# A change to a kernel

A Trainium2 kernel in raw Bass. Each change is traced through the code before it is run; then its result is given, and at the end why.

## The inputs

From the reference program:

~~~python
D_MODEL = 2048
BATCH = 1
SEQ = 512
DEPTH = 2
GRID_W = 64
CTX_LEN = 256
D_MIX = D_MODEL
D_CONV = D_MIX // 4
D_ATTN = D_MIX // 2
D_POOL = D_MIX // 4
N_HEADS = 8
V_DIM = D_ATTN // N_HEADS
QK_DIM = V_DIM // 2
ATTN_SCALE = QK_DIM ** -0.5
Q_BLOCK = 128
CONV_W = 3
POOL_WINDOWS = (2, 4, 8, 16)
N_POOL_GROUPS = 4
POOL_GROUP = D_POOL // N_POOL_GROUPS
ROPE_THETA = 10000.0
LN_EPS = 1e-5
RMS_EPS = 1e-5
DEEPNORM_ALPHA = (2 * DEPTH) ** 0.25
DEEPNORM_BETA = (8 * DEPTH) ** -0.25
SPLIT_SIZES = (D_CONV, D_CONV, D_CONV, D_CONV, D_ATTN, D_ATTN, D_ATTN, D_ATTN, D_POOL, D_POOL)
SPLIT_POINTS = tuple(int(s) for s in np.cumsum(SPLIT_SIZES)[:-1])
D_IN = sum(SPLIT_SIZES)
ATT_K_OFF = 4 * D_CONV + D_ATTN
ATT_V_END = 4 * D_CONV + 3 * D_ATTN
DEPTH_2 = 1
D_MIX_2 = D_MODEL
HEAD_DIM = 64
D_ATTN_2 = D_MIX_2 // 2
D_CONV_2 = D_MIX_2 - D_ATTN_2
N_Q_HEADS = D_ATTN_2 // HEAD_DIM
N_KV_HEADS = 4
GQA_GROUP = N_Q_HEADS // N_KV_HEADS
D_KV = N_KV_HEADS * HEAD_DIM
def setup_inputs(seed=0):
    out = dict(first_inputs(seed))
    for name, value in second_inputs(seed + 1).items():
        if name != "x":
            out[name + "_2"] = value
    return out
def setup_inputs(seed=0):
    import zlib
    import numpy as np
    out = dict(_drawn_inputs(seed))
    spreads = {}
    factors = {'ctx': 4.619,
     'b_mod': 6.473,
     'lam_q1': 8.0,
     'lam_k1': 8.0,
     'lam_q2': 8.0,
     'lam_k2': 8.0,
     'subln_g': 52.34,
     'pool_scale': 58.128,
     'sinks_2': 21.111,
     'rel_bias_2': 3.016}
    for name, (base, spread) in spreads.items():
        noise = np.random.default_rng([zlib.crc32(name.encode()), seed]).standard_normal(out[name].shape)
        drawn = base * np.exp(spread * noise) if base else spread * noise
        out[name] = __import__('jax').numpy.asarray(drawn.astype(out[name].dtype))
    for name, factor in factors.items():
        out[name] = (out[name] * factor).astype(out[name].dtype)
    return out
~~~

## The kernel

This version passes the check below. Parts that the changes do not touch are left out, as marked.

~~~python
import math
from contextlib import ExitStack
import numpy as np
import concourse.bass as bass
from concourse import mybir
F32 = mybir.dt.float32
F32R = mybir.dt.float32r
BF16 = mybir.dt.bfloat16
ALU = mybir.AluOpType
ACT = mybir.ActivationFunctionType
AX_X = mybir.AxisListType.X
P = 128
D = 2048
KT = D // P
SEQ, CTX = 512, 256
# ... lines 16 to 18 left out
PAD = max(WINDOWS) // 2
# ... lines 20 to 24 left out
BLOCK = 128
NEG = -3.0e38
MC = 512
MOD_KT = 2
MOD_TILES = KT // MOD_KT
MOD_COLS = MC // P
# ... lines 31 to 57 left out
M0_SLOTS = 4
# ... lines 59 to 69 left out
MOD_PARTS = 2 * MOD_TILES
MOD_LAYER = (0, 0, 1, 1, 2)
FIRST_OUT = {"c": [*range(11), 12, 13, 14, 11, 15], "a": [*range(11), 12, 13, 14, 15, 11]}
class At:
    def __init__(self, c, k=0, i=0):
        if isinstance(i, int):
            c, k, i = c + k * i, 0, 0
        self.c, self.k, self.i = c, k, i
    def __add__(self, n):
        return At(self.c + n, self.k, self.i)
    def __sub__(self, n):
        return self + -n
    @property
    def odd(self):
        assert self.k % 2 == 0
        return self.c % 2
    @property
    def half(self):
        assert self.k % 2 == 0
        return At(self.c // 2, self.k // 2, self.i)
    def times(self, n):
        return At(self.c * n, self.k * n, self.i)
    @property
    def val(self):
        return self.i * self.k + self.c if self.k else self.c
def build(nc, A, out):
    with ExitStack() as ctx:
        def sb(name, cols, dt=F32, rows=P):
# ... lines 98 to 101 left out
        def sem(name, credit=0):
            s = ctx.enter_context(nc.semaphore(name))
            credits[id(s)] = credit
            return s
# ... lines 106 to 112 left out
        xy = sb("xy", KT * SEQ)
# ... lines 114 to 117 left out
        ev = [sb(f"ev{n}", SEQ) for n in range(4)]
        evt = sb("evt", SEQ)
        work = sb("work", 4608)
        qb = sb("qb", SEQ)
        kb = sb("kb", CTX + 384)
        with nc.sbuf_tensor("c_ctx_row", [P, D], F32) as c_ctx_row:
# ... lines 124 to 129 left out
        modc = sb("modc", 5 * 48)
        csil = sb("csil", 48)
        ident = sb("ident", P)
        ones = sb("ones", P)
        edge = sb("edge", 4 * 16)
        lam = sb("lam", 2 * 8)
        sink = sb("sink", 16)
        small = sb("small", 32)
        msum = sb("msum", 2 * MOD_PARTS)
# ... lines 139 to 141 left out
        S = psum("S", 2048)
# ... lines 143 to 147 left out
        bias_row = kb[0:16, CTX:CTX + 384]
        mslot = (mraw[:, 0:MOD_KT * MC], mraw[:, MOD_KT * MC:])
        csil0 = rope[:, 0:KT * 32]
        mod0_sums, mod0_cols = misc, pv
        x_quarters = tuple(t.rearrange("p (k t) -> p k t", t=SEQ) for t in (gates[:, 0:4 * SEQ], c_ctx_row[:, 0:4 * SEQ]))
# ... lines 153 to 165 left out
        TOKENS = (slice(0, SEQ // 2), slice(SEQ // 2, SEQ))
# ... lines 167 to 180 left out
        y_pool_d = dram("y_pool_d", (P, 4, SEQ))
        m0_landed = [sem(f"m0_landed{n}") for n in range(4)]
        m0_used = sem("m0_used")
        m0_row = sem("m0_row")
# ... lines 185 to 191 stand in the diff
        u_evac = sem("u_evac")
        y_pre = sem("y_pre")
        y_pool_st = sem("y_pool_st")
        y_pool_ld = sem("y_pool_ld")
# ... lines 196 to 215 left out
        consts = sem("consts")
        rope_land = sem("rope_land")
        late_consts = sem("late_consts")
        setup_act = sem("setup_act")
        setup_dve = sem("setup_dve")
        setup_pe = sem("setup_pe")
# ... lines 222 to 291 left out
        def shown(s, n):
            n = (n if isinstance(n, At) else At(n)) + credits[id(s)]
            assert n.c > 0 or n.k, "a wait for nothing"
            return n.val
        def grant(eng, *sems):
            for s in sems:
                eng.sem_inc(s, credits[id(s)])
        def vec(name, c=0, n=1):
            a = VEC_AT[name]
            return vecs[:, bass.ds(c + a, n)]
# ... lines 302 to 318 left out
        UPPER = KT * CTX
# ... lines 320 to 323 left out
        def early_place(q):
            at = UPPER * (q % 2)
# ... lines 326 to 372 left out
        def _(sp):
            def load(j, src):
                sp.wait_ge(lo_done, shown(lo_done, (j - 1).times(2)))
                sp.dma_start(raw[:, j.odd * D:(j.odd + 1) * D], src).then_inc(raw_landed[j.odd], 16)
            def stream(phase, w, t0):
# ... lines 378 to 380 left out
                        load(j_at(phase, i, p), w[bass.ds(i * tiles + (t0 + p), 1)])
                if n_iter == 1:
                    body(0)
# ... lines 384 to 404 stand in the diff
                s = e % M0_SLOTS
                if e >= M0_SLOTS:
                    sp.wait_ge(m0_used, shown(m0_used, e - M0_SLOTS + 1))
                sp.dma_start(xy[:, s * D:(s + 1) * D], A["wm0"][e:e + 1]).then_inc(m0_landed[s], 16)
# ... lines 409 to 412 left out
            loop(sp, 1, N_CONV, cconv)
# ... lines 414 to 423 left out
            at = 0
# ... lines 425 to 429 left out
            for h, first, last, done, n in ((0, 0, 8, x_ready, x_at + 8), (0, 8, KT, pool_out, KT - POOL_FIRST),
# ... lines 431 to 434 left out
                sp.wait_ge(done, shown(done, n))
                if done is pool_out:
                    sp.wait_ge(x_ready, shown(x_ready, x_at + POOL_FIRST))
                sp.dma_start(out[:, first:last, TOKENS[h]], xy3[:, first:last, TOKENS[h]]).then_inc(out_st, 16)
            sp.wait_ge(out_st, shown(out_st, 6 * 16))
        @block.gpsimd
        def _(pool):
            def mods(phase, i, tiles=range(MOD_TILES), per=MOD_TILES):
                sets, col = MOD_OF[phase]
                first = (3 * D // MC * MOD_LAYER[sets[0]] + col // MOD_COLS - 2 * D // MC) * MOD_TILES
                for t in tiles:
                    m = At(CHUNK0[phase] * MOD_TILES + t, per, i)
                    pool.wait_ge(mod_used, shown(mod_used, m - 1))
                    pool.sem_inc(pool_step, 1)
                    pool.dma_start(mraw[:, m.odd * MOD_KT * MC:(m.odd + 1) * MOD_KT * MC],
                                   A["wm"][bass.ds(i * per + (first + t), 1)]).then_inc(mraw_landed[m.odd], 16)
            def store_bias(n):
                pool.dma_start(bias_d[2 * n * P * 384:2 * (n + 1) * P * 384].rearrange("(h q n) -> h q n", q=P, n=384),
                               bias_row[2 * n:2 * (n + 1), :].unsqueeze(1).broadcast_to([2, P, 384])).then_inc(bias_st, 16)
            def head_step(c):
                def load_v(i, waits=True):
                    l = PASS[c] - 1
                    if waits:
                        pool.wait_ge(pv_done, shown(pv_done, At(8 * PASS[c], 1, i)))
                        pool.sem_inc(pool_step, 1)
                    pool.dma_start(vtok[:, SEQ:SEQ + CTX], v_ctx[l][bass.ds(i, 1)]).then_inc(v_ld, 16)
                def step(i, attn=True, attn2=True):
                    if c == "c":
                        mods("chead", i, range(MOD_TILES // 4), MOD_TILES // 4)
                    else:
                        mods(c + "head", i, range(2))
                        if attn:
                            pool.wait_ge(qk_ready, shown(qk_ready, At(8 * PASS[c], 1, i)))
                            pool.sem_inc(pool_step, 1)
                        pool.dma_start(k_raw, k_ctx[PASS[c] - 1][bass.ds(i, 1)]).then_inc(k_ld, 16)
                        mods(c + "head", i, range(2, MOD_TILES))
                    if c == "c":
                        pool.wait_ge(qk_ready, shown(qk_ready, At(1, 1, i)))
                        pool.sem_inc(pool_step, 1)
                        pool.dma_start(k_ctx[0][bass.ds(i, 1)], kb[:, 0:CTX]).then_inc(k_st, 16)
                        pool.wait_ge(vt_evac, shown(vt_evac, At(1, 1, i)))
                        pool.sem_inc(pool_step, 1)
                        pool.dma_start(v_ctx[0][bass.ds(i, 1)], vtok[:, 0:CTX]).then_inc(v_st, 16)
                        return
                    if attn:
                        load_v(i - 1, waits=attn2)
# ... lines 481 to 487 stand in the diff
                    load_v(N_HEADS - 1)
                    for n in range(N_HEADS - 2, N_HEADS):
                        store_bias(n)
# ... lines 491 to 494 left out
            def pool_weights(l):
                pool.dma_start(work[:, POOLW:POOLW + 512], A["pool_w"][l]).then_inc(pool_w_land, 16)
            def residual(c, phase, x):
                T = TOK.get(c, SEQ)
                def body(i, begun=False):
                    for p in range(4):
# ... lines 501 to 507 left out
                        pool.sem_inc(pool_step, 1)
                        pool.dma_start((qb, kb)[p % 2][:, 0:T],
                                       x[:, bass.ds(i * 4 + p, 1), :]).then_inc(xin_land[p % 2], 16)
                        if phase == "cout":
                            k = i * 4 + p
                            if k < KT // 2:
                                pool.dma_start(early_x(k), A["xT"][:, k]).then_inc(early_x_land, 16)
                            else:
                                pool.dma_start(late_x(k), A["xT"][:, k]).then_inc(x_land, 16)
# ... lines 517 to 519 left out
                elif phase == "aout":
# ... lines 521 to 523 left out
                    loop(pool, 0, 4, body)
            def store(c, dst, count):
                pool.wait_ge(x_ready, shown(x_ready, count))
                pool.dma_start(dst, xy3 if c != "c" else xy[:, KT * CTX:].rearrange("p (k t) -> p k t", t=CTX))\
# ... lines 528 to 534 stand in the diff
                pool.dma_start(dst, src).then_inc(consts, 16)
            pool.dma_start(edge[:], A["edge"]).then_inc(late_consts, 16)
            def c_row(v):
                for h in range(2):
                    row = csil_d[v:v + 1, P // 2 * h:P // 2 * (h + 1), :].rearrange("o p k -> (o p k)")
                    pool.dma_start(c_rows[v][h], row.partition_broadcast(P)).then_inc(c_land, 16)
            pool.wait_ge(setup_dve, shown(setup_dve, 1))
# ... lines 542 to 550 left out
            pool.dma_start(rope, A["rope"]).then_inc(rope_land, 16)
# ... lines 552 to 571 left out
            pool.dma_start(work[:, 0:KT * CTX].rearrange("p (k t) -> p k t", t=CTX), c1_d).then_inc(x_land, 16)
            pool.wait_ge(bias_st, shown(bias_st, 16 * N_HEADS))
            residual("a", "aout", A["xT"])
            def kv1_store(i):
                pool.wait_ge(acc_free, shown(acc_free, a_at("kv1", i, 1) + 1))
                pool.sem_inc(pool_step, 1)
                pool.dma_start(k_ctx[1][bass.ds(i, 1)], kb[:, 0:CTX]).then_inc(k_st, 16)
                pool.wait_ge(vt_evac, shown(vt_evac, At(VT0["kv1"] + 1, 1, i)))
                pool.sem_inc(pool_step, 1)
# ... lines 581 to 602 left out
            def biases(i):
                pool.wait_ge(b_used, shown(b_used, At(0, 1, i)))
                pool.sem_inc(pool_step, 1)
                for e in range(2):
                    rows = bass.AP(bias_d.tensor, i * (2 * P * 384) + (e * P * 384 + BLOCK - 1), [[383, P], [1, 256]])
                    pool.dma_start(ev[1][:, 256 * e:256 * e + 256], rows).then_inc(b_ld, 16)
# ... lines 609 to 625 left out
        def _(act):
            def f(out, in_, func=ACT.Copy, **kw):
                return nc.scalar.activation(out, in_, func, **kw)
# ... lines 629 to 643 left out
            def modulate_pair(c, src, T, scale, bias, i, normed=None, to=whole):
                for s in range(2):
# ... lines 646 to 651 left out
                    f(inputs(c, h_hi, k), src(k), ACT.Identity, scale=scale(k), bias=bias(k)).then_inc(hhi_done, 1)
# ... lines 653 to 922 left out
            def inverse_deviation(c, to=t2):
# ... lines 924 to 926 left out
                f(to[:], t2[:], ACT.Exp, scale=-0.5).then_inc(ln_sd, 1)
            def squares_to_add(c, T, g, base=0):
                to = norm_buffers(c)[3]
                act.wait_ge(sq_added, shown(sq_added, At(D_AT[c], 4, g)))
                for n in range(4):
                    act.wait_ge(d_ready, shown(d_ready, At(D_AT[c] + n + 1, 4, g)))
                    f(to[n][:, 0:T], part(c, base + g * 4 + n, T), ACT.Square).then_inc(sq_ready, 1)
            def deviation(c, T, count):
# ... lines 935 to 939 left out
                f(var[:, 0:T], var[:, 0:T], ACT.Exp, scale=-0.5).then_inc(ln_sd, 1)
            def norm_affine(c, T, layer, first=0, last=KT):
                def body(i):
                    act.wait_ge(n_ready, shown(n_ready, At(LN_AT[c] + 1, 1, i)))
                    f(part(c, i, T), part(c, i, T), ACT.Identity, scale=vec(f"ln_g{layer}", i),
                      bias=vec(f"ln_b{layer}", i)).then_inc(x_ready, 1)
                loop(act, first, last, body)
# ... lines 947 to 978 stand in the diff
            mod0_row(2)
            hi(At(2))
            early_high(2)
            mod0_row(3)
            hi(At(3))
            mod0_row(4)
            early_high(3)
            mod0_row(5)
            hi(j_at("cconv", 0, 0))
            context_quarter(0)
            mod0_row(6)
            context_quarter(1)
            act.wait_ge(u_ctx_ready, shown(u_ctx_ready, 1))
            act.wait_ge(m0_used, shown(m0_used, M0_STEPS - M0_SLOTS + 1))
# ... lines 993 to 1000 left out
            for g in range(4):
                f(u_padded(True)[:, g, PAD:PAD + SEQ], S[:, SEQ * g:SEQ * (g + 1)]).then_inc(u_evac, 1)
# ... lines 1003 to 1066 left out
            def first_taps(c, done):
                act.wait_ge(conv_done, shown(conv_done, done + CONV0["glu"]))
                f(tile(xy, c + 8, SEQ), work[:, 0:SEQ], ACT.Identity, scale=vec("dw", c * TAPS), bias=vec("dw_b", c))
                f(t2[:], work[:, 1:1 + SEQ], scale=vec("dw", c * TAPS + 1)).then_inc(taps_begun, 1)
# ... lines 1071 to 1129 left out
            def attn2(i, proj=True, attn=True, silu=False, gate=True):
                for p in range(2):
# ... lines 1132 to 1154 left out
                    if attn and p == 1:
                        for e in range(2):
                            act.wait_ge(t2_done, shown(t2_done, At(e - 1, 2, i)))
                            f(s2[e][:, P:1024], S[:, 1024 * e + P:1024 * (e + 1)]).then_inc(t2_evac, 1)
# ... lines 1159 to 1174 left out
            def pw(i):
                for t in range(2):
                    j = j_at("pw", i, t)
                    hi(j + 1)
                    for s in range(2):
# ... lines 1180 to 1187 left out
                        f(ev[s][:], acc[a.odd][:, :], ACT.Identity,
                          bias=vec("b_pw", i * 4 + m)).then_inc(acc_free, 1)
                for s in range(4):
                    f(tile(h_hi, i * 4 + s, SEQ), tile(xy, i * 4 + s, SEQ)).then_inc(hhi_done, 1)
# ... lines 1192 to 1197 left out
            for k in (6, 7):
                act.wait_ge(old_ready, shown(old_ready, 8 * ST_NO["g"] + k + 1))
                act.wait_ge(ssq_added, shown(ssq_added, 16 * ST_NO["g"] + k + 3))
                f(ev[(k + 6) % 4][:], tile(xy, k, SEQ), ACT.Square).then_inc(ssq_ready, 1)
            def new_square(h, m):
# ... lines 1203 to 1205 left out
                f(ev[n % 4][:, TOKENS[h]], tile(xy, 14 + m, SEQ)[:, TOKENS[h]], ACT.Square).then_inc(ssq_ready, 1)
            def last_inverse(h):
# ... lines 1208 to 1212 left out
                f(last_dev[h], t2[:, TOKENS[h]], ACT.Exp, scale=-0.5).then_inc(ln_sd, 1)
            def last_affine(h, first, last):
                for k in range(first, last):
                    x = tile(xy, k, SEQ)[:, TOKENS[h]]
                    act.wait_ge(n_ready, shown(n_ready, LN_AT["g"] + KT * h + k + 1))
                    f(x, x, ACT.Identity, scale=vec("ln_g2", k), bias=vec("ln_b2", k)).then_inc(x_ready, 1)
# ... lines 1219 to 1227 left out
        def _(pe):
            mm = nc.tensor.matmul
# ... lines 1230 to 1246 left out
            UPPER_FIRST = [*range(KT // 2, KT), *range(KT // 2)]
            def weight_tile(j, a, T, h, first=False, beside=None, at=0, beside_n=3, ks=range(KT)):
                pe.wait_ge(acc_free, shown(acc_free, a - 1))
                product(acc[a.odd][:, 0:T], j, ks, split_before=h if first else None,
                        beside=beside, at=at, beside_n=beside_n).then_inc(tile_done, 1)
# ... lines 1252 to 1271 left out
                        pair_block(o, j_at("cconv", 0, 0), H_AT["c.h"], t, k)
            def early_block(q, t, n, of_x):
                j = At(q)
                if n == 0 and t % 2 == 0:
# ... lines 1276 to 1281 stand in the diff
                begins, ends = (q, n) == (0, 0), (q, n) == (3, 3)
                if not of_x:
                    begins = begins and t % 2 == 0
                mm(o, w_hi[:, w], h_hi[:, x], start=begins, stop=False, skip_group_check=not of_x)
                mm(o, w_hi[:, w], h_lo[:, x], start=False, stop=False, skip_group_check=not of_x)
                last = mm(o, w_lo[:, w], h_hi[:, x], start=False, stop=ends, skip_group_check=not of_x)
                if n == 3 and of_x == (q == 3) and t == 1:
                    last.then_inc(half_done, 1)
                if n == 3 and of_x == (q == 3) and t == 3:
                    last.then_inc(tile_done, 1)
                if ends and not of_x and t == 3:
                    last.then_inc(u_ctx_ready, 1)
            def first_pair(j, a, T, h, at=0, beside=None):
# ... lines 1295 to 1297 left out
                def block(t, k):
                    pair_block(o, j, h, t, k, at)
# ... lines 1300 to 1304 left out
                        if beside is not None:
                            beside()
                    if k >= lag:
                        block(1, k - lag)
# ... lines 1309 to 1328 stand in the diff
                pe.wait_ge(box_ready, shown(box_ready, n + 1))
                if n == 0:
                    pe.wait_ge(pool_w_land, shown(pool_w_land, 16))
                    pe.wait_ge(u_evac, shown(u_evac, 6))
# ... lines 1333 to 1336 left out
                mm(early_mix[:, 0:T], work[:, POOLW + P * g:POOLW + P * (g + 1)], early_d[:, 0:T],
# ... lines 1338 to 1360 left out
            def heads(c):
# ... lines 1362 to 1408 left out
                def mean_squares(i, osq):
                    pe.wait_ge(osq_done, shown(osq_done, At(h0, 1, i)))
                    mm(misc[:, 0:T], ones[:], osq[:, 0:T], start=True, stop=True).then_inc(ms_done, 1)
                def ctx_step(i, attn=True, norm=True):
                    for p in range(4):
                        early = isinstance(i, int) and i < 4 and p == 3
# ... lines 1415 to 1445 left out
                def step(i, proj=True, attn=True, norm=True, norm2=True):
# ... lines 1447 to 1461 left out
                    for p in range(4):
                        at, n = (phase, i) if proj else (c + "pool", 0)
# ... lines 1464 to 1502 left out
            def project_out(c, phase, last_head=None):
                T = TOK.get(c, SEQ)
                def first_tile():
                    j, a = j_at(phase, 0, 0), a_at(phase, 0, 0)
                    at, o = UPPER if c == "c" else 0, acc[a.odd][:, 0:T]
# ... lines 1508 to 1523 left out
                def body(i, beside=None, beside_n=3, last=False, tiles=range(4)):
                    for p in tiles:
                        weight_tile(j_at(phase, i, p), a_at(phase, i, p), T, H_AT[c + ".y"], p == 0,
                                    beside=beside if p == 0 else None, at=UPPER if c == "c" else 0, beside_n=beside_n,
                                    ks=UPPER_FIRST if c in "ca" and last and p == 3 else range(KT))
# ... lines 1529 to 1560 left out
            def last_deviation_sums(h):
                pe.wait_ge(dsum_ready, shown(dsum_ready, ST_NO["g"] + h + 1))
                mm(last_sums[h][0], ones[:], t1[:, TOKENS[h]], start=True, stop=True).then_inc(stat_done, 1)
                pe.wait_ge(ssum_ready, shown(ssum_ready, ST_NO["g"] + h + 1))
                mm(last_sums[h][1], ones[:], ssq[:, TOKENS[h]], start=True, stop=True).then_inc(stat_done, 1)
            def deviation_sums(c):
                pe.wait_ge(dsum_ready, shown(dsum_ready, ST_NO[c] + 1))
                mm(stats[0], ones[:], t1[:], start=True, stop=True).then_inc(stat_done, 1)
                pe.wait_ge(ssum_ready, shown(ssum_ready, ST_NO[c] + 1))
                mm(stats[1], ones[:], ssq, start=True, stop=True).then_inc(stat_done, 1)
            def mean(c, T):
                pe.wait_ge(rsum_ready, shown(rsum_ready, LN_NO[c] + 1))
                mm(pv[:, 0:T], ones[:], t1[:, 0:T], start=True, stop=True).then_inc(mean_done, 1)
            def added_squares_sum(c, T):
                _, squares, bank, _ = norm_buffers(c)
                pe.wait_ge(sqsum_ready, shown(sqsum_ready, SQ_AT[c] + 1))
                mm(bank[:, 0:T], ones[:], squares[:, 0:T], start=True, stop=True).then_inc(sq_used, 1)
            grant(pe, half_done, tile_done, s_ready, t_done, pv_done, vt_done, sq_used, pv2_done)
# ... lines 1579 to 1596 stand in the diff
                        early_block(*b)
                    at = to
            for b in early[at:]:
                early_block(*b)
            mod0_transposes(M0_GROUPS - 1)
# ... lines 1602 to 1718 left out
        def _(dve):
            tt, ts, stt = nc.vector.tensor_tensor, nc.vector.tensor_scalar, nc.vector.scalar_tensor_tensor
            phases_done = [0]
            def phase_done(name):
                dve.drain()
                dve.sem_inc(dve_phase, 1)
                assert DVE_PHASES[phases_done[0]] == name, name
                phases_done[0] += 1
            def lo(j, halves=(0, 1)):
                for h in halves:
                    dve.wait_ge(hi_done, shown(hi_done, j.times(2) + (h + 1)))
                    s = slice(j.odd * D + h * D // 2, j.odd * D + (h + 1) * D // 2)
                    tt(w_lo[:, s], raw[:, s], w_hi[:, s].bitcast(F32), ALU.subtract).then_inc(lo_done, 1)
# ... lines 1732 to 1757 left out
            def mod_tiles(phase, i, tiles):
                sets, _ = MOD_OF[phase]
                for t in tiles:
# ... lines 1761 to 1767 left out
                    def add(v, q, n, to):
                        at = MOD_PARTS * v + t * D // 2 // n + q
# ... lines 1770 to 2024 left out
            def early_pool(n):
                if n:
# ... lines 2027 to 2029 left out
                    to = u_padded(True)[:, g, PAD:PAD + SEQ] if is_x else part("c", 12 + g, CTX)
# ... lines 2031 to 2051 left out
            def box_means(box, d, T, g):
# ... lines 2053 to 2056 left out
                src, n, dst = 0, 1, 1
                while n < w:
# ... lines 2059 to 2061 left out
                    src, n, dst = dst, 2 * n, (2 if dst == 1 else 1)
# ... lines 2063 to 2097 left out
            def project_out(c, phase, alpha, which=None):
# ... lines 2099 to 2155 left out
                def last_tiles():
# ... lines 2157 to 2164 left out
                    def evacuated(h, m):
                        a, cols = a_at(phase, 3, 2 + m), TOKENS[h]
# ... lines 2167 to 2171 left out
                    def squares(h):
                        dve.drain()
                        dve.sem_inc(dsum_ready, 1)
# ... lines 2175 to 2177 left out
                        dve.sem_inc(ssum_ready, 1)
                    def variance(h):
                        cols = TOKENS[h]
# ... lines 2181 to 2183 left out
                        dve.sem_inc(last_rest_ready, 1)
# ... lines 2185 to 2211 left out
                    for k in range(DVE_LAST, KT):
                        x = part(c, k)[:, TOKENS[1]]
                        ts(x, x, vec("ln_g2", k), vec("ln_b2", k), ALU.mult, ALU.add).then_inc(dve_out, 1)
                if c == "c":
# ... lines 2216 to 2218 left out
                    dve.sem_inc(rsum_ready, 1)
                else:
# ... lines 2221 to 2226 left out
                    dve.sem_inc(rsum_ready, 1)
# ... lines 2228 to 2234 left out
                    dve.sem_inc(dsum_ready, 1)
# ... lines 2236 to 2239 left out
                    dve.sem_inc(ssum_ready, 1)
                phase_done(phase)
            def finish_stats(c):
# ... lines 2243 to 2248 left out
                stt(t2[:], stats[1], 1.0 / D, t2[:], ALU.mult, ALU.subtract).then_inc(dev_ready, 1)
# ... lines 2250 to 2285 left out
            nc.vector.memset(csil0, 0.0)
# ... lines 2287 to 2289 left out
            dve.wait_ge(setup_act, shown(setup_act, 1))
            stt(t2[:, 0:48], t1[:, 0:48], 1.0, vec("c0", 0, 48), ALU.add, ALU.mult)
            dve.drain()
            ts(csil[:], t2[:, 0:48], 0.5, None, ALU.mult)
            ts(csil0.rearrange("p (k n) -> p n k", n=32)[:, 0:2, :],
               t2[:, 0:2 * KT].rearrange("p (n k) -> p n k", n=2), 0.5, None, ALU.mult)
            dve.drain()
# ... lines 2297 to 2303 stand in the diff
                dve.drain()
                for w in range(2):
                    to = modc[:, 48 * w + 16 * what + 4 * Q:48 * w + 16 * what + 4 * (Q + 1)]
                    stt(to, part_sums.rearrange("p (s w) -> p w s", w=2)[:, w, :], float(what),
# ... lines 2308 to 2316 stand in the diff
                        last = stt(h_lo[:, to], x, mod(m, 1, k), h_hi[:, to].bitcast(F32), ALU.mult, ALU.subtract)
                    last.then_inc(e_lo, 1)
# ... lines 2319 to 2330 stand in the diff
                s = vec(f"subln{l}")
                ts(s, s, 1.0 - LAM_INIT[l], None, ALU.mult)
            dve.drain()
            for l in range(DEPTH):
                ts(lam[:, l:l + 1], lam[:, l:l + 1], -LAM_INIT[l], None, ALU.add)
# ... lines 2336 to 2348 stand in the diff
            lo(At(2))
            early_low(2)
            mod0_add(3)
            lo(At(3))
            mod0_add(4)
            early_low(3)
            mod0_add(5)
            lo(j_at("cconv", 0, 0))
            context_quarter(0)
            mod0_add(6)
# ... lines 2359 to 2368 left out
            for c, l in (("c", 0), ("a", 0), ("b", 1)):
# ... lines 2370 to 2413 left out
                if c == "b":
# ... lines 2415 to 2417 left out
                    dve.sem_inc(rest_ready, 1)
                    dve.wait_ge(stat_done, shown(stat_done, 2 * ST_NO["b"] + 2))
                    dve.wait_ge(mean_sq, shown(mean_sq, 1))
                    stt(t2[:], stats[1], 1.0 / D, t2[:], ALU.mult, ALU.subtract).then_inc(dev_ready, 1)
# ... lines 2422 to 2459 left out
            def glu(i, first=False):
                for ch in range(2):
# ... lines 2462 to 2466 left out
                    stt(work[:, TAPS - 1:TAPS - 1 + SEQ], evt[:], 1.0, ev[0][:], ALU.add, ALU.mult).then_inc(conv_done, 1)
# ... lines 2468 to 2488 left out
            def conv_silu(i):
                for s in range(2):
                    dve.wait_ge(th_done, shown(th_done, At(s - 1, 2, i)))
                    u = tile(xy, i * 2 + (6 + s), SEQ)
                    stt(u, ev[2 * s][:], 1.0, u, ALU.add, ALU.mult).then_inc(u2_ready, 1)
            def gate2(i):
                dve.wait_ge(acc_free, shown(acc_free, a_at("attn2", i, 1) + 1))
                stt(tile(xy, i, SEQ), evt[:], 1.0, ev[3][:], ALU.add, ALU.mult).then_inc(gate_used, 1)
            def attn2(i, proj=True, attn=True, silu=False, gate=True):
                B = ev[1][:, :].rearrange("p (e k) -> p e k", e=2)
                for p in range(2):
# ... lines 2500 to 2503 left out
                    if attn and p == 0:
                        dve.wait_ge(b_ld, shown(b_ld, At(0, 32, i)))
                        dve.wait_ge(pv2_done, shown(pv2_done, At(-1, 1, i)))
                        for e in range(2):
# ... lines 2508 to 2514 left out
                            if e == 1:
                                dve.sem_inc(b_used, 1)
# ... lines 2517 to 2571 left out
def rope_tables():
# ... lines 2573 to 2575 left out
    rows, cols = (t // 64).astype(np.float32), (t % 64).astype(np.float32)
# ... lines 2577 to 2581 left out
def edge_table():
    T = 64
    out = np.zeros((4, 16), np.float32)
    for g, w in enumerate(WINDOWS):
        for e in range(16):
            t = e if e < 8 else T - 16 + e
            lo, hi = max(t - w // 2, 0), min(t + w - w // 2, T)
# ... lines 2589 to 2601 left out
def kernel(x, c, ctx, c_ctx, w_mod, b_mod, w_in, conv_w, lam_q1, lam_k1, lam_q2, lam_k2, subln_g,
# ... lines 2603 to 2606 left out
    def cols(a):
        return np.asarray(a).reshape(-1, P).T
    def tiles(w):
        w = np.asarray(w)
        k, n = w.shape
        return w.reshape(k // P, P, n // P, P).transpose(2, 1, 0, 3).reshape(n // P, P, k)
    def tokens(a):
        return np.ascontiguousarray(np.asarray(a)[0].T.reshape(KT, P, -1).transpose(1, 0, 2))
    def by_group(t, pool=(0, 1)):
        order = [g + 4 * p for g in range(4) for p in (0, 2, 1, 3)]
# ... lines 2617 to 2622 stand in the diff
        w = np.asarray(w)
        w = w.reshape(KT, P, -1).transpose(2, 1, 0).reshape(-1, MOD_COLS, P, 2, D // 2)
        return w.transpose(0, 1, 3, 2, 4).reshape(-1, P, D // 2)
    heads2 = [4 * (2 * pair + e) + g for pair in range(2) for g in range(4) for e in range(2)]
    head_cols = np.concatenate([np.arange(64 * h, 64 * h + 64) for h in heads2])
    w2 = np.asarray(w_in_2)[0]
# ... lines 2629 to 2631 left out
    weave = lambda *a: np.stack(a, axis=1).reshape(-1, P, D)
    pw = tiles(np.asarray(w_pw_2)[0]).reshape(4, 2, P, D // 2).transpose(0, 2, 1, 3).reshape(4, P, D)
# ... lines 2634 to 2639 left out
    vec = {"b_mod0": cols(b_mod[0]), "b_mod1": cols(b_mod[1]), "b_mod2": cols(b_ada_2),
# ... lines 2641 to 2643 left out
           "ln_g0": cols(ln_g[0]), "ln_g1": cols(ln_g[1]), "ln_g2": cols(ln_g_2),
           "ln_b0": cols(ln_b[0]), "ln_b1": cols(ln_b[1]), "ln_b2": cols(ln_b_2),
           "dw": np.asarray(conv_w_2)[0].reshape(TAPS, 8, P).transpose(2, 1, 0).reshape(P, 8 * TAPS),
           "dw_b": cols(conv_b_2), "cln_g": cols(conv_ln_g_2), "cln_b": cols(conv_ln_b_2), "b_pw": cols(b_pw_2),
           "c0": cols(c), "c1": cols(c_ctx), "c2": cols(c_2)}
    onehot, bar = distance_tables()
    wo0 = tiles(w_out[0])
    wo0[-1] = np.roll(wo0[-1], D // 2, axis=1)
    arrays = {
        "w0": np.concatenate([by_group(tiles(w_in[0]), (1,)), wo0]),
# ... lines 2654 to 2660 stand in the diff
        "vecs": np.concatenate([vec[n] for n, _ in VECS], axis=1),
        "lam": np.stack([lams[2 * a + s][l] for l in range(DEPTH) for a in range(2) for s in range(2)]).reshape(512),
        "sinks": np.asarray(sinks_2)[0][heads2],
        "rel_bias": np.asarray(rel_bias_2)[:, heads2],
        "pool_w": np.asarray(pool_w).transpose(0, 2, 1, 3).reshape(DEPTH, P, 512),
        "ident": np.eye(P, dtype=np.float32), "rope": rope_tables(), "edge": edge_table(),
# ... lines 2667 to 2676 left out
~~~

## The check

Each version is built for the chip and then run in the instruction-level simulator with its race detector on. The run must end, and the outputs must be finite and agree with the reference within bounds. A version can fail by a data race, a semaphore race, a deadlock, NaN or inf, wrong values, a read of memory that it has not written, or a refusal by the build. The simulator fills memory that was never written with NaN and refuses most reads of bytes that still belong to an earlier tile.

## Change 1, to the kernel above

~~~diff
--- before.py
+++ after.py
@@ -185,7 +185,9 @@
         m0_cols = sem("m0_cols")
         m0_sum = sem("m0_sum")
         m0_mod = sem("m0_mod")
-        x0_landed = [sem(f"x0_landed{n}") for n in range(2)]
+        bias_made = sem("bias_made")
+        ident_land = sem("ident_land")
+        x0_landed = [sem(f"x0_landed{n}") for n in range(3)]
         e_hi = sem("e_hi")
         e_lo = sem("e_lo")
         u_ctx_ready = sem("u_ctx_ready")
@@ -384,21 +386,23 @@
                 else:
                     loop(sp, 0, n_iter, body)
             w0, w1, w2 = A["w0"], A["w1"], A["w2"]
-            def load_x(q):
+            def load_x(q, first=0, last=4):
                 if q >= 2:
                     sp.wait_ge(e_lo, shown(e_lo, 4 * (q - 1)))
-                sp.dma_start(x_quarters[q % 2], A["xT"][:, 4 * q:4 * (q + 1)]).then_inc(x0_landed[q % 2], 16)
-                sp.dma_start(work[:, 4 * q * CTX:4 * (q + 1) * CTX].rearrange("p (k t) -> p k t", t=CTX),
-                             A["ctxT"][:, 4 * q:4 * (q + 1)]).then_inc(x0_landed[q % 2], 16)
-            EARLY_LOADS = {0: 0, 7: 1, 12: 2, 17: 3}
-            EARLY_X = {4: 0, 8: 1, 13: 2, 18: 3}
+                ks = slice(4 * q + first, 4 * q + last)
+                landed = x0_landed[2 if last == 2 else q % 2]
+                sp.dma_start(x_quarters[q % 2][:, first:last], A["xT"][:, ks]).then_inc(landed, 16)
+                sp.dma_start(work[:, ks.start * CTX:ks.stop * CTX].rearrange("p (k t) -> p k t", t=CTX),
+                             A["ctxT"][:, ks]).then_inc(landed, 16)
+            EARLY_LOADS = {2: 0, 7: 1, 12: 2, 17: 3}
+            EARLY_X = {2: (0, 0, 2), 4: (0, 2, 4), 8: (1,), 13: (2,), 18: (3,)}
             FIRST_LOADS = {25: 0, 29: 1}
             for e in range(M0_STEPS):
                 if e in EARLY_LOADS:
                     q = EARLY_LOADS[e]
                     load(At(q), A["wp0"][q:q + 1])
                 if e in EARLY_X:
-                    load_x(EARLY_X[e])
+                    load_x(*EARLY_X[e])
                 if e in FIRST_LOADS:
                     p = FIRST_LOADS[e]
                     load(j_at("cconv", 0, p), w0[p:p + 1])
@@ -481,7 +485,7 @@
                 step(0, attn=False)
                 step(1, attn2=False)
                 if c == "a":
-                    pool.wait_ge(setup_dve, shown(setup_dve, 3))
+                    pool.wait_ge(bias_made, shown(bias_made, 1))
                     for i in range(2, N_HEADS):
                         step(i)
                         store_bias(i - 2)
@@ -528,7 +532,8 @@
                     .then_inc(x_st, 16)
             grant(pool, rest_done)
             pool.dma_start(vecs[:], A["vecs"]).then_inc(vecs_land, 16)
-            for dst, src in ((ident[:], A["ident"]), (ev[2][:], A["lam"].partition_broadcast(P)),
+            pool.dma_start(ident[:], A["ident"]).then_inc(ident_land, 16)
+            for dst, src in ((ev[2][:], A["lam"].partition_broadcast(P)),
                              (sink[:], A["sinks"].partition_broadcast(P)),
                              (ev[3][0:32, 0:16], A["rel_bias"]), (ev[3][0:32, 16:400], A["onehot"]),
                              (bias_row[:], A["negmask"])):
@@ -947,32 +952,38 @@
             grant(act, acc_free, exp_done, at_evac, var_ready, vt_evac, t2_evac)
             act.wait_ge(vecs_land, shown(vecs_land, 16))
             f(t1[:, 0:48], vec("c0", 0, 48), ACT.Tanh, scale=0.5).then_inc(setup_act, 1)
-            act.wait_ge(setup_dve, shown(setup_dve, 2))
-            f(small[:, 4:8], small[:, 0:4], ACT.Exp).then_inc(setup_act, 1)
             def mod0_row(g):
                 act.wait_ge(m0_used, shown(m0_used, 4 * (g + 1)))
                 if g >= 2:
-                    act.wait_ge(m0_cols, shown(m0_cols, g - 1))
+                    act.wait_ge(m0_cols, shown(m0_cols, g))
                 f(ev[g % 2][:], mod0_sums[:, :]).then_inc(m0_row, 1)
-            def early_high(q):
-                act.wait_ge(m0_mod, shown(m0_mod, q + 1))
-                act.wait_ge(x0_landed[q % 2], shown(x0_landed[q % 2], 32 * (q // 2 + 1)))
+            def mod0_half_row(h):
+                act.wait_ge(m0_used, shown(m0_used, 2 * (h + 1)))
+                f(ev[0][:, MC // 2 * h:MC // 2 * (h + 1)], mod0_sums[:, MC // 2 * h:MC // 2 * (h + 1)]).then_inc(m0_row, 1)
+            def early_high(q, first=0, last=4):
+                act.wait_ge(m0_mod, shown(m0_mod, q + 2 if q else last // 2))
+                landed = x0_landed[2 if last == 2 else q % 2]
+                act.wait_ge(landed, shown(landed, 32 * (q // 2 + 1)))
                 if q >= 2:
                     act.wait_ge(tile_done, shown(tile_done, q - 1))
                 x_place, ctx_place = early_place(q)
-                for n in range(4):
+                for n in range(first, last):
                     k = 4 * q + n
                     f(h_hi[:, x_place(n)], x_quarters[q % 2][:, n, :], scale=mod(0, 1, k)).then_inc(e_hi, 1)
                     f(h_hi[:, ctx_place(n)], ctx_tile(k), scale=mod(1, 1, k)).then_inc(e_hi, 1)
             def context_quarter(q):
-                act.wait_ge(m0_mod, shown(m0_mod, 5 + q))
+                act.wait_ge(m0_mod, shown(m0_mod, 6 + q))
                 if q == 0:
                     act.wait_ge(tile_done, shown(tile_done, 3))
                 for i in range(2 * q, 2 * q + 2):
                     modulate_pair("c.h", ctx_tile, CTX, *by_set(1), i)
+            mod0_half_row(0)
             hi(At(0))
-            mod0_row(0)
-            early_high(0)
+            early_high(0, 0, 2)
+            mod0_half_row(1)
+            early_high(0, 2, 4)
+            act.wait_ge(setup_dve, shown(setup_dve, 2))
+            f(small[:, 4:8], small[:, 0:4], ACT.Exp).then_inc(setup_act, 1)
             mod0_row(1)
             hi(At(1))
             early_high(1)
@@ -1276,6 +1287,8 @@
                     pe.wait_ge(lo_done, shown(lo_done, j.times(2) + (1 + t // 2)))
                 if t == 0:
                     pe.wait_ge(e_lo, shown(e_lo, 4 * q + n + 1))
+                if (q, t, n, of_x) == (0, 3, 0, True):
+                    pe.wait_ge(bias_made, shown(bias_made, 1))
                 w = slice(j.odd * D + (4 * t + n) * P, j.odd * D + (4 * t + n + 1) * P)
                 x = early_place(q)[0 if of_x else 1](n)
                 o = S[:, SEQ * t:SEQ * (t + 1)] if of_x else acc[t // 2][:, CTX * (t % 2):CTX * (t % 2 + 1)]
@@ -1309,20 +1322,30 @@
             def mod0_step(e, slot):
                 g, part_k = e // 4, e % 4
                 pe.wait_ge(m0_landed[slot], shown(m0_landed[slot], 16 * (e // M0_SLOTS + 1)))
-                if g >= 1 and part_k == 0:
-                    pe.wait_ge(m0_row, shown(m0_row, g))
+                if g == 0:
+                    h, part_k = e // 2, e % 2
+                    to = mod0_sums[:, MC // 2 * h:MC // 2 * (h + 1)]
+                    for q in range(8):
+                        k, rows = 8 * part_k + q, slice(32 * (q % 4), 32 * (q % 4 + 1))
+                        last = mm(to[rows, :], csil0[:, 32 * k:32 * (k + 1)],
+                                  xy[:, slot * D + MC // 2 * q:slot * D + MC // 2 * (q + 1)],
+                                  start=part_k == 0 and q < 4, stop=part_k == 1 and q >= 4)
+                    last.then_inc(m0_used, 1)
+                    return
+                if part_k == 0:
+                    pe.wait_ge(m0_row, shown(m0_row, g + 1))
                 to = mod0_sums
                 for q in range(4):
                     k = 4 * part_k + q
                     last = mm(to[32 * q:32 * (q + 1), :], csil0[:, 32 * k:32 * (k + 1)],
                               xy[:, slot * D + MC * q:slot * D + MC * (q + 1)], start=part_k == 0, stop=part_k == 3)
                 last.then_inc(m0_used, 1)
-            def mod0_transposes(g):
+            def mod0_transposes(g, cols=range(MOD_COLS)):
                 to, row = mod0_cols, ev[g % 2]
-                pe.wait_ge(m0_row, shown(m0_row, g + 1))
+                pe.wait_ge(m0_row, shown(m0_row, g + 2 if g else cols.stop // 2))
                 if g >= 1:
-                    pe.wait_ge(m0_sum, shown(m0_sum, g))
-                for s in range(MOD_COLS):
+                    pe.wait_ge(m0_sum, shown(m0_sum, g + 1))
+                for s in cols:
                     last = nc.tensor.transpose(to[:, P * s:P * (s + 1)], row[:, P * s:P * (s + 1)], ident[:])
                 last.then_inc(m0_cols, 1)
             def early_product(n):
@@ -1579,18 +1602,21 @@
             pe.wait_ge(setup_dve, shown(setup_dve, 1))
             early = [(q, t, n, of_x) for q in range(3) for t in range(4) for n in range(4) for of_x in (True, False)]
             early += [(3, t, n, of_x) for of_x in (False, True) for t in range(4) for n in range(4)]
-            FIRST_EARLY, KEPT = 4, 5
+            early[0:32] = [(0, t, n, of_x) for first in (0, 2) for t in range(4) for n in (first, first + 1) for of_x in (True, False)]
+            FIRST_EARLY, KEPT = 2, 5
             at = 0
             for e in range(M0_STEPS):
-                if e and e % 4 == 0:
+                if e == 2:
+                    pe.wait_ge(ident_land, shown(ident_land, 16))
+                    mod0_transposes(0, range(0, 2))
+                    pe.wait_ge(consts, shown(consts, 5 * 16))
+                    mm(S[0:16, 3 * SEQ:3 * SEQ + 384], ev[3][0:32, 0:16], ev[3][0:32, 16:400], start=True, stop=True)\
+                        .then_inc(setup_pe, 1)
+                if e == 4:
+                    mod0_transposes(0, range(2, 4))
+                elif e and e % 4 == 0:
                     mod0_transposes(e // 4 - 1)
                 mod0_step(e, e % M0_SLOTS)
-                if e == 1:
-                    pe.wait_ge(consts, shown(consts, 6 * 16))
-                    mm(S[0:16, 3 * SEQ:3 * SEQ + 384], ev[3][0:32, 0:16], ev[3][0:32, 16:400], start=True, stop=True)\
-                        .then_inc(setup_pe, 1)
-                if e == FIRST_EARLY:
-                    pe.wait_ge(setup_dve, shown(setup_dve, 3))
                 if e >= FIRST_EARLY:
                     to = (len(early) - KEPT) * (e - FIRST_EARLY + 1) // (M0_STEPS - FIRST_EARLY)
                     for b in early[at:to]:
@@ -2297,7 +2323,7 @@
             dve.sem_inc(setup_dve, 1)
             def mod0_add(g):
                 Q, what, part_sums = g % 4, 1 - g // 4, msum[:, 8 * (g % 2):8 * (g % 2 + 1)]
-                dve.wait_ge(m0_cols, shown(m0_cols, g + 1))
+                dve.wait_ge(m0_cols, shown(m0_cols, g + 2))
                 nc.vector.tensor_reduce(part_sums.rearrange("p (s w) -> p s w", w=2),
                                         mod0_cols[:, :].rearrange("p (s q n) -> p s n q", s=4, q=4)[:, :, 0:2, :],
                                         AX_X, ALU.add).then_inc(m0_sum, 1)
@@ -2308,9 +2334,23 @@
                         vec("b_mod0", 16 * what + 4 * Q, 4), ALU.add, ALU.add)
                 dve.drain()
                 dve.sem_inc(m0_mod, 1)
-            def early_low(q):
+            def mod0_half_add(h):
+                part_sums = msum[:, 4 * h:4 * (h + 1)]
+                dve.wait_ge(m0_cols, shown(m0_cols, h + 1))
+                nc.vector.tensor_reduce(part_sums.rearrange("p (s w) -> p s w", w=2),
+                                        mod0_cols[:, MC // 2 * h:MC // 2 * (h + 1)]
+                                        .rearrange("p (s q n) -> p s n q", s=2, q=4)[:, :, 0:2, :],
+                                        AX_X, ALU.add).then_inc(m0_sum, 1)
+                dve.drain()
+                for w in range(2):
+                    at = 48 * w + 16 + 2 * h
+                    stt(modc[:, at:at + 2], part_sums.rearrange("p (s w) -> p w s", w=2)[:, w, :], 1.0,
+                        vec("b_mod0", 16 + 2 * h, 2), ALU.add, ALU.add)
+                dve.drain()
+                dve.sem_inc(m0_mod, 1)
+            def early_low(q, first=0, last=4):
                 x_place, ctx_place = early_place(q)
-                for n in range(4):
+                for n in range(first, last):
                     k = 4 * q + n
                     for m, (to, x) in enumerate(((x_place(n), x_quarters[q % 2][:, n, :]), (ctx_place(n), ctx_tile(k)))):
                         dve.wait_ge(e_hi, shown(e_hi, 8 * q + 2 * n + m + 1))
@@ -2319,12 +2359,20 @@
             def context_quarter(q):
                 for i in range(2 * q, 2 * q + 2):
                     modulate_pair("c.h", ctx_tile, CTX, *by_set(1), i)
-            dve.wait_ge(consts, shown(consts, 6 * 16))
+            mod0_half_add(0)
+            lo(At(0))
+            early_low(0, 0, 2)
+            dve.wait_ge(setup_pe, shown(setup_pe, 1))
+            tt(bias_row[:], bias_row[:], S[0:16, 3 * SEQ:3 * SEQ + 384], ALU.add).then_inc(bias_made, 1)
+            mod0_half_add(1)
+            early_low(0, 2, 4)
+            dve.wait_ge(consts, shown(consts, 5 * 16))
             pairs = ev[2][:, :].rearrange("p (a s d) -> p a s d", s=2, d=QK)
             t1p = t1[:, 0:256].rearrange("p (a d) -> p a d", d=QK)
             tt(t1p, pairs[:, :, 0, :], pairs[:, :, 1, :], ALU.mult)
             dve.drain()
             nc.vector.tensor_reduce(small[:, 0:4], t1p, AX_X, ALU.add).then_inc(setup_dve, 1)
+            mod0_add(1)
             dve.wait_ge(setup_act, shown(setup_act, 2))
             for l in range(DEPTH):
                 tt(lam[:, l:l + 1], small[:, 5 + 2 * l:6 + 2 * l], small[:, 4 + 2 * l:5 + 2 * l], ALU.subtract)
@@ -2336,13 +2384,7 @@
             for name in ("cln_g", "cln_b"):
                 s = vec(name, 0, 8)
                 ts(s, s, 0.5, None, ALU.mult)
-            dve.wait_ge(setup_pe, shown(setup_pe, 1))
-            tt(bias_row[:], bias_row[:], S[0:16, 3 * SEQ:3 * SEQ + 384], ALU.add).then_inc(setup_dve, 1)
-            lo(At(0))
             dve.wait_ge(late_consts, shown(late_consts, 16))
-            mod0_add(0)
-            early_low(0)
-            mod0_add(1)
             lo(At(1))
             early_low(1)
             mod0_add(2)
@@ -2617,6 +2659,8 @@
         order += [16 + h + 8 * p for h in range(8) for p in range(4)]
         order += [48 + g + 4 * p for g in range(4) for p in pool]
         return t[order]
+    def first_columns(w):
+        return w.reshape(2, 8, P, 3, 4, 2, MC // 2)[:, :, :, 1, 0].transpose(3, 0, 2, 1, 4).reshape(4, P, D)
     def by_quarter(t):
         return t.reshape(4, P, 4, D // 4).transpose(2, 1, 0, 3).reshape(4, P, D)
     def mod_weight(w):
@@ -2654,7 +2698,9 @@
         "wp0": by_quarter(tiles(w_in[0])[48:52]),
         "w1": np.concatenate([by_group(tiles(w_in[1])), tiles(w_out[1])]),
         "w2": np.concatenate([weave(ga, gb, gc), tiles(k2), tiles(v2), weave(q2, g2), pw, tiles(wo2)]),
-        "wm0": np.asarray(w_mod)[0].reshape(4, 4, P, 3, 4, MC)[:, :, :, 1::-1].transpose(3, 4, 0, 2, 1, 5).reshape(2 * KT, P, D),
+        "wm0": np.concatenate([first_columns(np.asarray(w_mod)[0]),
+                               np.asarray(w_mod)[0].reshape(4, 4, P, 3, 4, MC)[:, :, :, 1::-1].transpose(3, 4, 0, 2, 1, 5)
+                               .reshape(2 * KT, P, D)[4:]]),
         "wm": np.concatenate([mod_weight(np.asarray(w_mod)[0][:, 2 * D:]), mod_weight(w_mod[1]),
                               mod_weight(np.asarray(w_ada_2)[0])]),
         "xT": tokens(x), "ctxT": tokens(ctx),
~~~

### Trace

**Step 1. The diff, hunk by hunk.**
- Semaphores: `bias_made`, `ident_land`, and a third `x0_landed`.
- SP: `load_x(q, first, last)` splits quarter 0 in two. The first weight tile moves from e=0 to e=2.
- Pool: `store_bias` waits on `bias_made` instead of `setup_dve` 3. `ident` leaves `consts`, so five DMAs remain there.
- ACT: `mod0_half_row`, a split `early_high(0)`, a later Exp into `small`, and shifted `m0_cols` and `m0_mod` counts.
- PE early block: wait on `bias_made` at (0,3,0,True).
- PE `mod0_step`: group 0 is done as two halves of 256 columns in `misc`. `mod0_transposes` takes a column range into `pv`.
- PE loop: reordered `early[0:32]`, FIRST_EARLY 2, bias product at e=2.
- DVE: `mod0_half_add`, split `early_low`, bias and `lam` work moved.
- Host: `first_columns` replaces rows 0..3 of `wm0`.

**Step 2. Landing counts.** The selector is `x0_landed[2 if last == 2 else q % 2]`. Part (0,0,2) brings semaphore 2 to 32. Part (0,2,4) brings semaphore 0 to 32, q=2 brings it to 64, and q=1 and q=3 bring semaphore 1 to 32 and 64. The ACT waits are `32 * (q // 2 + 1)`: 32, 32, 32, 64, 64. Could q=2 feed the wait for 32? Its load waits for `e_lo` 4, which follows all of `early_high(0, 2, 4)`, so no. The two DMAs of each pair are waited for at their full total, as the Trainium skill's DMA page requires. Destination slices `[:, first:last]` and `ks` agree in size, and `ctx_tile(0)` and `ctx_tile(1)` lie in the first part.

**Step 3. Host layout.** `reshape(2, 8, P, 3, 4, 2, 256)` covers 2048 by 6144. Index `[:, :, :, 1, 0]` keeps what=1, Q=0, and the transpose gives (h, K half, P, 8, 256), that is row e=2h+part with column block q. The PE uses `h, part_k = e // 2, e % 2`, `k = 8 * part_k + q`, and reads `xy` at 256q. These match. The old array is cut by `[4:]`, dropping exactly that group, so there are still 32 rows.

**Step 4. Group 0 in `misc`.** At e=0, q=0..3 start one quadrant each and q=4..7 add to the same quadrants. At e=1 all eight add, with stop on the last four. At e=2, h=1 starts again in the same bank. The Trainium skill's PSUM page says a start clears bits over the whole bank by quadrant but leaves the data. The first half is finished by then, so only its bits go.

Can ACT's read of columns 0:256 collide with that e=2 write? At e=2 the PE first runs `mod0_transposes(0, range(0, 2))`, which waits for `m0_row` 1, the increment of `mod0_half_row(0)`. The read therefore completes first. The second half row needs `m0_used` 4, and step 4 needs `m0_row` `g + 1` = 2. No overlap there either.

**Step 5. `pv` bank.** Half 0 writes columns 0:256, and DVE reads them after `m0_cols` 1. Half 1's transposes at e=4 have no `m0_sum` wait, since that one is under `g >= 1`. Is there a PE write against a DVE read in one bank? The transposes wait for `m0_row` 2. ACT gives that after `early_high(0, 0, 2)`, which waits for `m0_mod` 1, which DVE raises after the reduce and two drains. The order is closed by that chain. Group 1 at e=8 waits for `m0_sum` 2, after half 1's reduce.

**Step 6. Count shifts.** `m0_row`, `m0_cols`, `m0_sum` and `m0_mod` each gain one. Transposes of g wait for row g+2: 3 for g=1. `mod0_add(g)` waits for cols g+2: 3. `mod0_row(2)` rewrites `ev[0]` after cols 2, both half transposes. `early_high(1)` waits for mod 3, after `mod0_add(1)`. `context_quarter(0)` waits for 6, that is two halves plus groups 1..4, and group 4 is what=0, Q=0. All agree.

**Step 7. `mod0_half_add` arithmetic.** 256 splits as s=2, q=4, n=32, and n 0:2 are the two conditioning rows. The sums occupy `msum` 4h..4h+3. The target 48w+16+2h matches the old 48w+16·what+4Q at what=1, Q=0, and `b_mod0` at 16+2h matches too. Drains stand between the reduce and the `stt`, and before the increment. `vecs` reached DVE's order through `setup_act` 1, which follows `vecs_land`.

**Step 8. Bias in S bank 3.** The PE waits for `consts` 80; the five remaining DMAs give 80. DVE waits for `setup_pe`, which also orders its read of `bias_row`. The first early block on bank 3 is (0,3,0,True), index 12 of the new order, and waits for `bias_made`. Earlier blocks use S banks 0..2 and `acc`. `ident` is waited for before its first transpose.

**Step 9. Reordered blocks.** The first 32 entries run n 0,1 for t 0..3, then n 2,3. Starts occur only at n=0. For the context in `acc[t // 2]`, t=0 starts and t=1 finds clear bits at n=0, hence overwrites; later blocks add. `e_lo` waits at t=0 ask 1, 2, then 3, 4. `half_done` at (0,1,3,False) follows all of t 0,1, and `tile_done` at (0,3,3,False) is entry 31, still the last of q=0. The PE completes matmuls in program order.

**Step 10. Deadlock walk.** With 32 steps and 128 blocks, `to` = 123(e−1)//30: 4 at e=2, 12 at e=4, 16 at e=5, 20 at e=6.
- At e=2 the blocks need `e_lo` 2. ACT does half row 0, `hi(At(0))`, `early_high(0,0,2)`; DVE does half add 0, `lo`, `early_low(0,0,2)`. The loads were issued at SP e=2, before any `m0_used` wait.
- At e=5 `bias_made` is needed. DVE reaches it before `mod0_half_add(1)`.
- At e=6 `e_lo` 3 and 4 need half 1, transposed at e=4.
- At e=8 `m0_row` 3 needs ACT past the Exp, which needs `setup_dve` 2. DVE gives that after `early_low(0, 2, 4)` and before `mod0_add(1)`.
- At e=10 the first q=1 block needs `lo(At(1))` and `e_lo` 5, from loads at SP e=7 and 8. `mod0_add(1)` was fed at e=8.
- At e=17 q=2 begins; its modulation was transposed at e=12, and `tile_done` 1 came at e=9.
- At e=25 q=3 begins; its modulation came at e=16, and q=1 ended at e=17, before e=24 needs `mod0_row(5)`. `tile_done` 3 falls at e=25, before e=28 needs `mod0_row(6)`.

No cycle appears.

**Step 11. Moved `lam` work.** DVE reads `ev[2]` later, but `mod0_row` writes only `ev[0]` and `ev[1]`. Exp still waits for `setup_dve` 2, and DVE still waits for `setup_act` 2. Waits for the old `setup_dve` 3 or `consts` 96 in left-out lines cannot be checked; none is printed.

**Step 12. Weighing.** No fault was found. The riskiest new access is the second pair of transposes into `pv` beside DVE's reduce of the first pair. It is closed by `act.wait_ge(m0_mod, shown(m0_mod, q + 2 if q else last // 2))` ahead of `mod0_half_row(1)`. The forecast is a pass.

Verdict before the run: it passes the check (chance of passing: 87 in 100).

### Result

The version passed the check. It also gave the right result on a Trainium2 chip.

## Why change 1 passed

A near version failed with a data race:

~~~text
RaceCondition: Single-core race (core 0)
READ(ident) without proper synchronization with prior op WRITE(ident) that updates consts to 16, but this READ only waited on consts >= 0. The prior op is SDMA packets on SWDGE queue 0 (qPoolDynamic) engines 0,1,2,3,4,5,6,7,8,9,10,11,12,13,14,15 (#1 on engine 0).
Prior Instruction I-877 :  PL DMACopy out=[dt.float32@ident_set:[[128, 128], [1, 128]]] in=[dt.float32@in_ident_set:[[128, 128], [1, 128]]] queue=qPoolDynamic mode=Copy oob_is_err=True cce_op=AluOpType.bypass single_packet=False ant_dge_precooked=False  update:S[consts]+=16
[cut]
~~~

From that version to this one:

~~~diff
--- before.py
+++ after.py
@@ -187,4 +187,5 @@
         m0_mod = sem("m0_mod")
         bias_made = sem("bias_made")
+        ident_land = sem("ident_land")
         x0_landed = [sem(f"x0_landed{n}") for n in range(3)]
         e_hi = sem("e_hi")
@@ -532,5 +533,6 @@
             grant(pool, rest_done)
             pool.dma_start(vecs[:], A["vecs"]).then_inc(vecs_land, 16)
-            for dst, src in ((ident[:], A["ident"]), (ev[2][:], A["lam"].partition_broadcast(P)),
+            pool.dma_start(ident[:], A["ident"]).then_inc(ident_land, 16)
+            for dst, src in ((ev[2][:], A["lam"].partition_broadcast(P)),
                              (sink[:], A["sinks"].partition_broadcast(P)),
                              (ev[3][0:32, 0:16], A["rel_bias"]), (ev[3][0:32, 16:400], A["onehot"]),
@@ -1606,6 +1608,7 @@
             for e in range(M0_STEPS):
                 if e == 2:
+                    pe.wait_ge(ident_land, shown(ident_land, 16))
                     mod0_transposes(0, range(0, 2))
-                    pe.wait_ge(consts, shown(consts, 6 * 16))
+                    pe.wait_ge(consts, shown(consts, 5 * 16))
                     mm(S[0:16, 3 * SEQ:3 * SEQ + 384], ev[3][0:32, 0:16], ev[3][0:32, 16:400], start=True, stop=True)\
                         .then_inc(setup_pe, 1)
@@ -2364,5 +2367,5 @@
             mod0_half_add(1)
             early_low(0, 2, 4)
-            dve.wait_ge(consts, shown(consts, 6 * 16))
+            dve.wait_ge(consts, shown(consts, 5 * 16))
             pairs = ev[2][:, :].rearrange("p (a s d) -> p a s d", s=2, d=QK)
             t1p = t1[:, 0:256].rearrange("p (a d) -> p a d", d=QK)
~~~

The change moves the first PE transposes from e == 4 to e == 2. `nc.tensor.transpose(..., ident[:])` reads a tile that a Pool DMA fills. In the starting kernel, `pe.wait_ge(consts, shown(consts, 6 * 16))` ran at e == 1, ahead of every transpose, and covered `ident` because its DMA was one of six counted on `consts`.

The near version called `mod0_transposes(0, range(0, 2))` before that wait. Its message names the `ident` DMA, which "updates consts to 16", and a read that "only waited on consts >= 0". The reading instruction is cut off; it is likely the first transpose. The wait on `m0_row` orders the transpose behind ACT's row copy, not behind this DMA.

This version gives the DMA its own semaphore and puts `pe.wait_ge(ident_land, shown(ident_land, 16))` directly ahead of the call. The bias product and DVE then wait for `5 * 16`, which equals the five DMAs left on `consts`; `6 * 16` would never be reached there (not run).

The deciding rule is in the message and in the Trainium skill's DMA page: a DMA's data has landed only once its full increment has arrived. The page adds that several DMAs in flight together on one semaphore can fill each other's count, so a count short of their total does not show which of them has landed.

The trace in hindsight. The forecast was right. Step 8 decided it: "`ident` is waited for before its first transpose" closes the near version's race, and its count of 80 matches five DMAs of 16. Step 12 ranked the `pv` reuse as riskiest instead; that access is ordered as step 5 says.

Recounted: 128 blocks and 32 steps give 4, 12, 16 and 20 at e = 2, 4, 5 and 6, and q = 1, 2 and 3 begin at e = 10, 17 and 25.

Step 11 left open waits in left-out lines for the old `setup_dve` 3 or `consts` 96; the completed run settles that none blocks.

To carry over. When a change moves an engine's first read of a DMA-filled constant earlier, check that a wait covering that DMA's full increment still stands ahead of the read. If the DMA moves to its own semaphore, recount every printed wait on the old one.
